# A change to a kernel

A Trainium2 kernel in raw Bass. Each change is traced through the code before it is run; then its result is given, and at the end why.

## The inputs

From the reference program:

~~~python
D_MODEL = 1024
BATCH = 1
SEQ = 256
DEPTH = 1
DEC_BATCH = 1
DEC_SEQ = 64
PAST_LEN = 128
CHUNK = 64
GLA_HEADS = 4
GLA_DK = D_MODEL // 2 // GLA_HEADS
GLA_DV = D_MODEL // GLA_HEADS
GLA_RANK = 16
GLA_GATE_NORM = 16.0
GLA_NORM_EPS = 1e-5
RWKV_HEAD = 64
RWKV_DIM = D_MODEL
RWKV_HEADS = RWKV_DIM // RWKV_HEAD
RWKV_W_RANK = 64
RWKV_A_RANK = 64
RWKV_G_RANK = 128
RWKV_GN_EPS = 64e-5
SSM_INNER = 2 * D_MODEL
SSM_HEADDIM = 64
SSM_HEADS = SSM_INNER // SSM_HEADDIM
SSM_GROUPS = 4
SSM_STATE = 128
SSM_CONV = 4
SSM_CONV_DIM = SSM_INNER + 2 * SSM_GROUPS * SSM_STATE
SSM_NORM_EPS = 1e-5
N_EXPERTS = 64
TOP_K = 8
N_EXPERT_GROUPS = 8
TOPK_GROUPS = 4
D_EXPERT = D_MODEL // 4
D_SHARED = D_EXPERT
ROUTED_SCALE = 2.5
MOE_BLOCK = 256
DN_ALPHA = (2.0 * DEPTH) ** 0.25
DN_BETA = (8.0 * DEPTH) ** -0.25
LN_EPS = 1e-5
N_GATE = 3 * D_MODEL
GLA_PROJ = 2 * GLA_HEADS * GLA_DK + 2 * GLA_HEADS * GLA_DV + GLA_RANK
SSM_PROJ = SSM_INNER + SSM_CONV_DIM + SSM_HEADS
~~~

The reference program's inputs, by name, type and shape:

~~~text
x_prompt: float32 [1, 256, 1024]
x_sample: float32 [1, 64, 1024]
state_gla: float32 [1, 1, 4, 128, 256]
state_rwkv: float32 [1, 1, 16, 64, 64]
state_rwkv_shift: float32 [1, 1, 1, 3328]
state_ssm: float32 [1, 1, 32, 64, 128]
state_ssm_conv: float32 [1, 1, 3, 3072]
ln_in_g: float32 [1024]
ln_in_b: float32 [1024]
w_in: float32 [1, 1024, 14640]
gla_wa2: float32 [1, 16, 512]
gla_ba: float32 [1, 512]
gla_norm_g: float32 [1, 256]
gla_wo: float32 [1, 1024, 1024]
rwkv_mu: float32 [1, 3328]
rwkv_w0: float32 [1, 1024]
rwkv_w2: float32 [1, 64, 1024]
rwkv_a0: float32 [1, 1024]
rwkv_a2: float32 [1, 64, 1024]
rwkv_g2: float32 [1, 128, 1024]
rwkv_k_k: float32 [1, 1024]
rwkv_k_a: float32 [1, 1024]
rwkv_r_k: float32 [1, 16, 64]
rwkv_ln_g: float32 [1, 1024]
rwkv_ln_b: float32 [1, 1024]
rwkv_wo: float32 [1, 1024, 1024]
ssm_conv_w: float32 [1, 4, 3072]
ssm_conv_b: float32 [1, 3072]
ssm_dt_bias: float32 [1, 32]
ssm_a_log: float32 [1, 32]
ssm_d: float32 [1, 32]
ssm_norm_g: float32 [1, 2048]
ssm_wo: float32 [1, 2048, 1024]
w_out: float32 [1, 1024, 1024]
ln1_g: float32 [1, 1024]
ln1_b: float32 [1, 1024]
w_router: float32 [1, 1024, 64]
router_bias: float32 [1, 64]
exp_w1: float32 [1, 64, 1024, 256]
exp_w3: float32 [1, 64, 1024, 256]
exp_w2: float32 [1, 64, 256, 1024]
sh_w1: float32 [1, 1024, 256]
sh_w3: float32 [1, 1024, 256]
sh_w2: float32 [1, 256, 1024]
ln2_g: float32 [1, 1024]
ln2_b: float32 [1, 1024]
~~~

## The kernel

This version passes the check below. Parts that the changes do not touch are left out, as marked.

~~~python
import concourse.bass as bass
from concourse import mybir
from contextlib import ExitStack
FP32 = mybir.dt.float32
I32 = mybir.dt.int32
ALU = mybir.AluOpType
ACT = mybir.ActivationFunctionType
AX = mybir.AxisListType
D = 1024
KT = D // 128
NTOK = 320
TT3 = 3
L = 64
NCH = NTOK // L
NPC = NCH - 1
HIST = 3
CW = HIST + L
T_RW = 0
T_MISC = 26
T_XBC = 27
T_Z = 51
T_GLA = 67
# ... lines 23 to 42 stand in the diff
C_ID, C_ONE, C_BLK, C_M2, C_ML, C_E, C_RST, C_LH, C_PM, C_SEL, C_TRI, C_IOTA = (
# ... lines 44 to 58 left out
def hybrid_layer(nc, io):
    ctx = ExitStack()
    with ctx:
        sems = {}
        def sem(name):
            if name not in sems:
                sems[name] = ctx.enter_context(nc.semaphore(name))
            return sems[name]
        ut = nc.dram_tensor("projected", (NT, 128, NCH, CW), FP32, kind="Internal").ap()
# ... lines 68 to 73 left out
        VEC = sb("feature_vectors", NV)
        HISTS = sb("history", NT, 2, HIST)
        H0 = sb("h0", TT3, D)
        H0T = sb("h0T", KT, NTOK)
        REGION = sb("region", 53100 - (NC + NV + NT * 6 + TT3 * D + KT * NTOK))
# ... lines 79 to 117 left out
        WR = take(RING, KT, 128)
        STG = take(RING, NCH, CW)
# ... lines 120 to 133 left out
        SHO, GLAST, GSL = take(2, 26), take(8), take(L)
        GATE, BVL, RN, ZERO = take(8, L), take(8, L), take(8, L), take(D)
        CV, CVO = take(RING, NCH, L), take(2, 24, HIST)
# ... lines 137 to 141 left out
        OMU = REGION[:, at[0] + 2048:at[0] + 2048 + T_MISC]
# ... lines 143 to 148 left out
        def quad_sum(b):
# ... lines 150 to 157 stand in the diff
            return STG[:, i, :, HIST + 32 * j:HIST + 32 * j + 32]
# ... lines 159 to 182 left out
        ROWS = [shaped(REGION[:, (24576 if k < 3 else 0) + k % 3 * 4096:][:, 0:4096], 4, D) for k in range(6)]
# ... lines 184 to 232 left out
        def unit_in(u, i):
            ring, _, n = unit_weights(u)
# ... lines 235 to 245 left out
        def sum_rows(e, k):
            t, w = k // 2, 128 if k < 4 else 64
            rw = ROWS[k][0:w]
# ... lines 249 to 273 left out
        GB = REGION[:, mixer_base + 2 * D + 176:mixer_base + 2 * D + 192]
# ... lines 275 to 281 left out
        def _(sp):
            x = io['x'].rearrange("t p d -> p t d")
            sp.dma_start(H0[:, 0, :], x[:, 0, :]).then_inc(sem("x_first_or_halves_in"), 16)
            sp.dma_start(H0[:, 1, :], x[:, 1, :]).then_inc(sem("x_rest_or_shared_in"), 16)
            sp.dma_start(H0[0:64, 2, :], x[0:64, 2, :]).then_inc(sem("x_last_or_values_or_router_in"), 16)
            def weights(m, i, first=False):
# ... lines 288 to 296 stand in the diff
            sp.dma_start(HISTS[:, :, :, :], io['hist']).then_inc(sem("vectors_in"), 16)
            def paired(p):
                ring, a = pair_weights(p)
                for k in range(2):
                    n = RING + 2 * p + k
# ... lines 302 to 308 stand in the diff
                sp.dma_start(LNB[:, k, :], io['lnv'][k:k + 1, :].to_broadcast([128, D])).then_inc(sem("ln_in"), 16)
            for k in range(2):
                sp.dma_start(LORA[64 * k:64 * k + 64], io['small_w'][64 * k:64 * k + 64, k * D:k * D + D]
                             ).then_inc(sem("small_w_in"), 16)
            sp.dma_start(G2, io['small_w'][:, 2 * D:3 * D]).then_inc(sem("small_w_in"), 16)
            def paired_out(p):
                for n in (RING + 2 * p, RING + 2 * p + 1):
# ... lines 316 to 325 stand in the diff
            def first_rows(a, e, landed):
                sp.dma_start(USS[:, 0, a:e], ut[a:e, :, 0, HIST:CW].rearrange("t p w -> p t w")).then_inc(sem(landed), 16)
# ... lines 328 to 330 left out
            for p in range(PAIRS):
                if p + 4 < PAIRS:
                    paired(p + 4)
                if p + 2 >= PAIRS:
                    for n in range(RING + 2 * (p + 2), RING + 2 * (p + 2) + 2):
                        weights(n // RING, n % RING)
                if p > 0:
                    paired_out(p - 1)
                if p == 5:
                    stored(10)
                    first_rows(0, 10, "rw_us0")
                if p == 9:
# ... lines 343 to 359 stand in the diff
                sp.wait_ge(sem("state_out"), 16 * (s + 1))
# ... lines 361 to 364 left out
            for s in range(2):
# ... lines 366 to 380 stand in the diff
                sp.dma_start(XC, ut[T_XBC:T_XBC + 24, :, c, HIST:CW].rearrange("t p w -> p t w")).then_inc(sem("conv_in"), 16)
            def dt_rows(c):
# ... lines 383 to 389 stand in the diff
            dt_rows(0)
            for n in range(N_S0, N_S0 + HEAD_S // 2):
                weights(n // RING, n % RING)
            state_out(1)
            for s in range(2):
                sp.dma_start(io['out_conv'][s], CVO[:, s]).then_inc(sem("last_rows_out"), 16)
            sp.wait_ge(sem("last_rows_out"), 64)
            for n in range(N_S0 + HEAD_S // 2, N_SSM):
                weights(n // RING, n % RING)
            for i in range(RING):
                sp.wait_ge(sem(f"store_done{i}"), 16 * (N_S0 // RING + 1))
            def z_rows(c):
                sp.wait_ge(sem("ss_z_free"), c + 1)
                sp.dma_start(UZ, ut[T_Z:T_Z + 16, :, c, HIST:CW].rearrange("t p w -> p t w")).then_inc(sem("ss_z_in"), 16)
# ... lines 404 to 413 left out
            sp.dma_start(io['out_ssm'][0], SN).then_inc(sem("state_out"), 16)
            sp.wait_ge(sem("state_out"), 48)
            sp.dma_start(SN, io['st_ssm']).then_inc(sem("state_in"), 16)
# ... lines 417 to 419 left out
            sp.dma_start(io['out_ssm'][1], SN).then_inc(sem("state_out"), 16)
            weights((N_GLA - 1) // RING, (N_GLA - 1) % RING)
            sp.wait_ge(sem("phase_over"), ENG * 3)
            sp.dma_start(WA2, io['small_w'][:, 3 * D:3 * D + 512]).then_inc(sem("small_w_in"), 16)
            for i in range(RING):
                sp.wait_ge(sem(f"store_done{i}"), 16 * ((T_GATE - 1 - i) // RING + 2))
            def gla(c):
                sp.wait_ge(sem("rows_free"), c + (NCH + 2))
                sp.dma_start(UA, ut[T_MISC, :, c, HIST:CW]).then_inc(sem("rows_in"), 16)
                sp.wait_ge(sem("gate_silu"), c + NCH)
                sp.dma_start(UG, ut[T_GLA:T_GLA + 24, :, c, HIST:CW].rearrange("t p w -> p t w")).then_inc(sem("rows_in"), 16)
                for f in range(FILL_G if c is not NPC else 0):
                    weights(c * (FILL_G // RING) + (N_GLA + f) // RING, (N_GLA + f) % RING)
            def gla_out(s):
                sp.wait_ge(sem("gl_state"), (NPC if s == 0 else NCH) + 1)
                sp.dma_start(io['out_gla'][s], SG).then_inc(sem("state_out"), 16)
# ... lines 436 to 439 left out
            def mixer_weights(d, q, done):
                sp.wait_ge(sem("tile_done"), done)
                sp.dma_start(WR[:, q, :, :], io['wo'][d, q, :, :, :]).then_inc(sem(f"weights_in{q}"), 16)
            def load_unit(u, done):
                d, q = unit_feature(u)
                ring, slots_of, _ = unit_weights(u)
                for k, i in enumerate(slots_of):
                    sp.wait_ge(sem("tile_done"), done[k])
                    sp.dma_start(ring[:, i, :, :], io['wo'][d + k, q, :, :, :]).then_inc(sem(unit_in(u, i)[0]), 16)
# ... lines 449 to 453 left out
            sp.dma_start(SG, io['st_gla']).then_inc(sem("state_in"), 16)
            for k, q in enumerate(MIX_ORDER[:3]):
                mixer_weights(1, q, NT + 1 + k)
            for k in range(2):
                sp.dma_start(LN1[:, k, :], io['lnv'][2 + k:3 + k, :].to_broadcast([128, D])).then_inc(sem("ln_in"), 16)
            gla_out(1)
            sp.wait_ge(sem("phase_over"), ENG * 4)
            for i in range(RING):
                sp.wait_ge(sem(f"store_done{i}"), 16 * ((NT + RING - 1 - i) // RING + 1))
            def gates(d, p):
                for g in range(3):
                    sp.dma_start(GT[:, 8 * g + d, :, :], ut[T_GATE + 8 * g + d, :, :, HIST:CW]).then_inc(sem(f"gates_in{p}"), 16)
# ... lines 466 to 475 left out
            for u in range(4, UNITS):
                if u == 8:
                    sp.wait_ge(sem("tile_done"), freed(5))
                    sp.dma_start(WOUT, io['w_out']).then_inc(sem("w_out_in"), 16)
# ... lines 480 to 485 left out
            sp.dma_start(WRT, io['w_router']).then_inc(sem("x_last_or_values_or_router_in"), 16)
            sp.dma_start(RB, io['router_bias'].to_broadcast([128, NE])).then_inc(sem("x_last_or_values_or_router_in"), 16)
            sp.wait_ge(sem("merged"), 8)
            sp.dma_start(slot[1][1], io['moe_w'][NE, :, :]).then_inc(sem("x_rest_or_shared_in"), 16)
            def up_weights(e, r, i):
                sp.dma_start(W13[r][i], io['moe_w'][e, :, 0:4096]).then_inc(sem(f"weights_in{r}"), 16)
            def down_weights(e, r, i):
                sp.dma_start(W2[r][i], io['moe_w'][e, :, 4096:6144]).then_inc(sem(DOWN_IN[r]), 16)
# ... lines 494 to 513 left out
            for k in range(2):
                sp.dma_start(LN2[:, k, :], io['lnv'][4 + k:5 + k, :].to_broadcast([128, D])).then_inc(sem("ln_in"), 16)
            def rows_in(k):
# ... lines 517 to 521 left out
                sp.dma_start(ROWS[k][0:128 if k < 4 else 64], rows).then_inc(sem(f"early_in_or_rows_in{k}"), 16)
# ... lines 523 to 544 left out
            for k, t in enumerate((1, 0)):
                sp.wait_ge(sem("scaled"), k + 1)
                sp.dma_start(io['out_y'][t], ACC[:, t, :]).then_inc(sem("y_out"), 16)
            sp.wait_ge(sem("scaled"), TT3)
            for h in range(2):
                sp.dma_start(io['out_y'][2, 0:64, 512 * h:512 * h + 512], head(ACC, h)[:, 2, 0:512]).then_inc(sem("y_out"), 16)
            sp.wait_ge(sem("y_out"), 16 * (TT3 + 1))
        @block.tensor
        def _(pe):
            mm, turned = nc.tensor.matmul, nc.tensor.transpose
# ... lines 555 to 561 stand in the diff
                if ks[-1] == KT - 1:
                    last.then_inc(sem("tile_done"), 1)
            def project(m, i):
                project_part(m, i, range(KT))
            def project_pair(m, p):
                pair = m * 4 + p
                u = p % 2
                ring, a = pair_weights(p)
# ... lines 570 to 577 left out
                for i in (a, b):
# ... lines 579 to 585 stand in the diff
                pe.wait_ge(sem("weights_summed"), pair + 1)
# ... lines 587 to 589 left out
                product(Z, lambda k: ring[:, a, KH + k, :], lambda k: H0H[:, KH + k, 0], True)
# ... lines 591 to 597 left out
            def first_part(i, cols):
                for k in range(KT):
                    last = mm(PS[:, 6 + i, cols], WR[:, i, k, :], H0T[:, k, cols], start=(k == 0), stop=(k == KT - 1))
                return last
            for t in range(2):
                pe.wait_ge(sem("h_ready"), t + 1)
                for k in range(KT):
# ... lines 605 to 618 stand in the diff
            for i in range(2):
# ... lines 620 to 623 left out
            with pe.Fori(0, PAIRS // 4) as m:
# ... lines 625 to 658 left out
            def values(c):
                pe.wait_ge(sem(f"rw_us{c % 2}"), rows_in_at(c))
                if c == 0:
                    pe.wait_ge(sem("x_last_or_values_or_router_in"), 32)
                heads(split(4), lambda j: USS[:, c % 2, 16 + j], lambda j: E, True, **full).then_inc(sem("rw_vtok"), 1)
            def variance(c):
                pe.wait_ge(sem("rw_copied"), c * 4 + 4)
                for x in range(2):
                    last = mm(bank(4 + x)[:, 256:512], BLK, in_two(SQ)[:, x], **full)
# ... lines 668 to 676 stand in the diff
                    fill(1, first)
# ... lines 678 to 694 left out
                for r in range(6):
# ... lines 696 to 709 left out
                    if r == 0:
                        fill(2, first)
                        pe.wait_ge(sem("rw_tok"), one)
# ... lines 713 to 724 stand in the diff
                        for j in range(8):
# ... lines 726 to 732 left out
                if c == NPC:
# ... lines 734 to 746 stand in the diff
                heads_onto(split(2), lambda j: BTOK[:, j], lambda j: SAS[:, j], True, False, True).then_inc(sem("rw_solved"), 1)
# ... lines 748 to 760 stand in the diff
                    pe.wait_ge(sem("small_w_in"), 48)
# ... lines 762 to 769 left out
            def ssm(c):
                def fill(f, ks=range(KT)):
                    project_part(c * (FILL_S // RING) + (N_SSM + f) // RING, (N_SSM + f) % RING, ks)
# ... lines 773 to 809 left out
                last.then_inc(sem("mixed"), 1)
# ... lines 811 to 834 left out
            def gla(c):
                def fill(f):
                    if c is not NPC:
                        project(c * (FILL_G // RING) + (N_GLA + f) // RING, (N_GLA + f) % RING)
# ... lines 839 to 852 left out
                if c is NPC:
                    pe.wait_ge(sem("tile_moved"), NT + 2)
# ... lines 855 to 879 left out
                last.then_inc(sem("mixed"), 1)
# ... lines 881 to 896 left out
            def merge_part(d, q, b):
                pe.wait_ge(sem(f"weights_in{q}"), d * 16 + 16 * ((NT + RING - 1 - q) // RING + 1))
# ... lines 899 to 949 left out
            pe.wait_ge(sem("x_last_or_values_or_router_in"), 64)
# ... lines 951 to 1044 left out
            def hidden(n, r, loads):
                pe.wait_ge(sem("x_left"), n + 2)
                pe.wait_ge(sem(f"weights_in{r}"), loads * 32 + 16 * mixer_loads(r))
# ... lines 1048 to 1139 left out
        def _(act):
            def a_(out, in_, f, **kw):
                return nc.scalar.activation(out, in_, f, **kw)
            act.dma_start(ID, io['consts'][:, C_ID:C_ID + 128]).then_inc(sem("ident_in"), 16)
            act.dma_start(GBR, io['lnv'][0:2, :].rearrange("r (k f) -> (r k) f", f=128)).then_inc(sem("ident_in"), 16)
# ... lines 1145 to 1150 left out
            for t in range(TT3):
# ... lines 1152 to 1155 left out
                for k in range(KT if t == 0 else KT // 2):
                    a_(H0T[:, k, t * 128:t * 128 + w], banks(2 * t, 2, KT, 128)[:, k, 0:w], ACT.Identity,
                       scale=GB[:, k:k + 1], bias=GB[:, KT + k:KT + k + 1])
                act.drain().then_inc(sem("h0T_ready"), 1)
                if t == 0:
                    nc.scalar.sem_inc(sem("tile_moved"), 2)
            act.wait_ge(sem("vectors_in"), 32)
            for i in range(RING):
# ... lines 1164 to 1193 stand in the diff
                act.drain().then_inc(sem("quad_kept"), 1)
            def edges(n):
                i = n % RING
# ... lines 1197 to 1215 stand in the diff
            for p in range(PAIRS):
# ... lines 1217 to 1238 left out
            def front_exp(c):
                act.wait_ge(sem("rw_cs"), c + 1)
                a_(G, CS, ACT.Exp, scale=-DECAY)
                a_(GI, CS, ACT.Exp, scale=DECAY)
                a_(GP, GP, ACT.Exp, scale=-DECAY)
# ... lines 1244 to 1250 stand in the diff
                a_(in_two(VS), pair(4), ACT.Copy)
                act.drain().then_inc(sem("ss_btm"), 1)
                fill(0)
                if ahead:
                    front_low(c + 1)
                fill(1)
                act.wait_ge(sem("rw_bktok"), one)
                a_(in_two(BTOK), pair(2), ACT.Copy)
                a_(in_two(KTOK), pair(2, 256), ACT.Copy)
                act.drain().then_inc(sem("rw_tok"), 1)
                for r in range(5):
                    act.wait_ge(sem("rw_inverse"), c * 6 + (r + 1))
                    if r in (0, 4):
                        a_(PTT[:, :, r // 4, :], w[:, :, r // 4], ACT.Copy)
# ... lines 1265 to 1272 stand in the diff
                        front_decay(c + 1)
                act.wait_ge(sem("rw_late"), one)
                act.wait_ge(sem("rw_gate"), one)
                a_(GATE, b[3], ACT.Copy)
                act.drain().then_inc(sem("rw_gated"), 1)
# ... lines 1278 to 1286 stand in the diff
                if n == PRE:
                    front_low(0)
                if n == PRE + 1:
                    front_decay(0)
                if n == PRE + 2:
# ... lines 1292 to 1303 left out
            nc.scalar.sem_inc(sem("ss_bcs"), 1)
# ... lines 1305 to 1310 left out
            def ssm(c):
                def fill(f):
                    move(c * (FILL_S // RING) + (N_SSM + f) // RING, (N_SSM + f) % RING)
# ... lines 1314 to 1350 left out
            def gla(c):
                def fill(f):
                    if c is not NPC:
                        move(c * (FILL_G // RING) + (N_GLA + f) // RING, (N_GLA + f) % RING)
# ... lines 1355 to 1386 left out
            def keep_unit(u, made, x, region):
                act.wait_ge(sem("quad"), 7 * (PAIRS + u) + made)
# ... lines 1389 to 1393 left out
            for u in range(UNITS):
                X, Z, W = (PS[:, 3 * (u % 2) + x, 0:160] for x in range(3))
                act.wait_ge(sem("quads_out"), PAIRS + u + 1)
# ... lines 1397 to 1427 left out
            nc.scalar.sem_inc(sem("x_left"), 1)
# ... lines 1429 to 1470 left out
        def _(dve):
# ... lines 1472 to 1525 left out
            dve.wait_ge(sem("x_last_or_values_or_router_in"), 16)
# ... lines 1527 to 1541 left out
            nc.vector.sem_inc(sem("token_sums"), 1)
# ... lines 1543 to 1545 left out
            nc.vector.sem_inc(sem("quads_out"), 2)
            def shift(n):
# ... lines 1548 to 1550 left out
                tt(out, STG[:, i, :, HIST - 1:CW - 1], now, sub)
                dve.drain()
                stt(out, out, VEC[:, V_MU + n:V_MU + n + 1], now, mul, add)
                dve.drain().then_inc(sem("tile_mixed"), 1)
            def quads(p):
                u, a, b = p % 2, 2 * (p % 2), 2 * (p % 2) + 1
# ... lines 1557 to 1562 stand in the diff
                for j in range(2):
                    tt(quad_out(b, j), kept(u, 2 + j), X, add)
                dve.wait_ge(sem("quad"), 7 * p + 7)
# ... lines 1566 to 1572 stand in the diff
            for n in range(RING):
                shift(n)
            for p in range(PAIRS):
                quads(p)
                for n in range(RING + 2 * p, min(RING + 2 * p + 2, T_MISC)):
                    paired_shift(n)
            meet(dve, 1)
            nc.vector.sem_inc(sem("rw_state"), 1)
            dve.wait_ge(sem("consts_in_or_rows_kept"), 16)
# ... lines 1582 to 1590 stand in the diff
                    if q:
                        dve.drain()
                    stt(CV[:, i], STG[:, i, :, q:q + L], tap(q), CV[:, i], mul, add)
                dve.drain().then_inc(sem("tile_mixed"), 1)
                nc.vector.sem_inc(sem(f"store_done{i}"), 16)
# ... lines 1596 to 1626 left out
            def front_bonus(c):
                dve.wait_ge(sem("rw_bonus"), c + 1)
                if c == 0:
                    dve.wait_ge(sem("x_last_or_values_or_router_in"), 32)
# ... lines 1631 to 1637 left out
            def rwkv(c, late, ahead):
# ... lines 1639 to 1645 left out
                if not late:
                    front_bonus(0)
# ... lines 1648 to 1657 stand in the diff
                       bank(k2, 4, 128), over(M2, 4, 0, 128), mul)
# ... lines 1659 to 1669 left out
                if late:
                    late_root(0)
                dve.wait_ge(sem("rw_scores"), c * 3 + 3)
# ... lines 1673 to 1682 stand in the diff
                    if rd > 1:
                        dve.wait_ge(sem("rw_inverse"), c * 6 + rd)
# ... lines 1685 to 1688 left out
                    if rd == 0 and late:
# ... lines 1690 to 1698 stand in the diff
                        front_sums(c + 1)
                    if rd == 4 and ahead:
# ... lines 1701 to 1707 left out
                if ahead:
                    front_keys(c + 1)
# ... lines 1710 to 1716 stand in the diff
                tt(in_two(SS), in_two(SS), pair(2), add)
# ... lines 1718 to 1721 left out
                dve.tensor_copy(in_two(YS), pair(0))
# ... lines 1723 to 1737 stand in the diff
            tt(SQ, KK, KK, mul)
# ... lines 1739 to 1743 left out
            convolve(PRE + 1)
# ... lines 1745 to 1769 left out
            nc.vector.sem_inc(sem("ss_z_free"), 1)
# ... lines 1771 to 1787 left out
            def late(c):
# ... lines 1789 to 1794 left out
            def ssm(c):
# ... lines 1796 to 1820 left out
                dve.wait_ge(sem("mixed"), one)
# ... lines 1822 to 1831 left out
                nc.vector.sem_inc(sem("ss_z_free"), 1)
# ... lines 1833 to 1858 left out
            nc.vector.sem_inc(sem("rows_free"), 1)
            nc.vector.sem_inc(sem("gl_out"), 1)
# ... lines 1861 to 1885 left out
                dve.wait_ge(sem("mixed"), NCH + one)
# ... lines 1887 to 2058 left out
            nc.vector.sem_inc(sem("shared_free"), 2)
# ... lines 2060 to 2089 left out
            for t in range(2):
# ... lines 2091 to 2093 left out
                nc.vector.sem_inc(sem("shared_free"), 1)
# ... lines 2095 to 2099 left out
            nc.vector.sem_inc(sem("shared_free"), 1)
            nc.vector.sem_inc(sem("y_left"), 1)
            nc.vector.sem_inc(sem("y_right"), 1)
            nc.vector.sem_inc(sem("rows_out"), 2)
# ... lines 2104 to 2145 left out
            def turned_back(p):
                ts(OH[:, p].rearrange("p a b -> p (a b)")[:, 0:NTOK], CON[:, C_IOTA:C_IOTA + NTOK], TKI[:, p:p + 1],
# ... lines 2148 to 2154 stand in the diff
                for i in range(2):
# ... lines 2156 to 2159 left out
                    dve.tensor_copy(INFOF[:, t, :, i, 2], VEC[:, V_TOK8 + t:V_TOK8 + t + 1].to_broadcast([128, len(FETCHED)]))
# ... lines 2161 to 2165 left out
            for n in range(NP):
# ... lines 2167 to 2169 left out
                if n + 2 in FETCHED:
                    nc.vector.sem_inc(sem("onehot"), 1)
# ... lines 2172 to 2206 left out
            with dve.If(more > 0):
                dve.memset(ROWS[0][:, 0, :], 0.0)
                dve.drain().then_inc(sem("cleared"), 1)
                with dve.Fori(0, NP) as m:
                    for b in range(NBLK - 1):
                        n = m * (NBLK - 1) + (NP + b)
                        onehot(m, b % 2, b + 1)
                        x_step(n, b % 2, True, True)
# ... lines 2215 to 2221 stand in the diff
            dve.drain()
# ... lines 2223 to 2242 left out
        def _(pool):
            ptt, mul, add, sub = pool.tensor_tensor, ALU.mult, ALU.add, ALU.subtract
            flat = lambda x: x.rearrange("p a b -> p (a b)")
            def weight_sums(p):
                u = p % 2
                ring, a = pair_weights(p)
                b = a + 1
                S1, S2, S3, S4 = (flat(WSUM[u][:, x]) for x in range(4))
                A11, A12, A21, A22 = (flat(ring[:, i, k * KH:k * KH + KH, :]) for i in (a, b) for k in range(2))
                for i in (a, b):
# ... lines 2253 to 2259 stand in the diff
                ptt(S3, A11, A21, sub)
# ... lines 2261 to 2278 left out
            nc.gpsimd.sem_inc(sem("rows_free"), 1)
# ... lines 2280 to 2297 left out
                pool.drain()
# ... lines 2299 to 2323 stand in the diff
                rwkv(c, True, True)
# ... lines 2325 to 2351 left out
            nc.gpsimd.sem_inc(sem("token_sums"), 1)
            for q, done in ((2, NT + 5), (3, NT + 7), (1, NT + 8)):
                if q == 1:
                    for i in range(RING):
                        pool.wait_ge(sem(f"store_done{i}"), 16 * ((NT + RING - 1 - i) // RING + 1))
# ... lines 2357 to 2359 left out
                nc.gpsimd.sem_inc(sem("token_sums"), 1)
            last_slot = pool.to_reg(SLOTS - 1)
            def scatter(m, p, n):
                pool.wait_ge(sem("y_left"), n + 2)
                pool.wait_ge(sem("y_right"), n + 2)
                nc.gpsimd.sem_inc(sem("rows_taken"), 1)
# ... lines 2366 to 2371 left out
                nc.gpsimd.sem_inc(sem("rows_out"), 1)
# ... lines 2373 to 2385 left out
            with pool.If(more > 0):
                pool.wait_ge(sem("tokens"), TT3)
                nc.gpsimd.sem_inc(sem("rows_out"), 2)
# ... lines 2389 to 2436 left out
    a['w_in'] = np.ascontiguousarray(_tiles(wp, 128))
# ... lines 2438 to 2494 left out
def kernel(**inputs):
# ... lines 2496 to 2501 left out
    io = {k: nc.dram_tensor(k, v.shape, _mybir.dt.from_np(v.dtype), kind="ExternalInput").ap() for k, v in a.items()}
    for n, s in _OUTS:
        io['out_' + n] = nc.dram_tensor('out_' + n, s, _mybir.dt.float32, kind="ExternalOutput").ap()
# ... lines 2505 to 2508 left out
    rw = r['out_rwkv'].reshape(2, 2, 64, 8, 64).transpose(0, 3, 1, 4, 2).reshape(2, 16, 64, 64)
# ... lines 2510 to 2517 left out
~~~

## The check

Each version is built for the chip and then run in the instruction-level simulator with its race detector on. The run must end, and the outputs must be finite and agree with the reference within bounds. A version can fail by a data race, a semaphore race, a deadlock, NaN or inf, wrong values, a read of memory that it has not written, or a refusal by the build. The simulator fills memory that was never written with NaN and refuses most reads of bytes that still belong to an earlier tile. The race detector takes semaphore waits and drains, with what follows from them, as order. Queue order serves between TensorE's matmuls and transposes, except in the row-tile case below; on another engine it does not order a compute instruction's write after an earlier compute instruction's read, whatever the distance. It also counts as data races, when nothing orders them, two engines on one PSUM bank and 32-partition quadrant, reads included; two matmuls from different row tiles of one tiling mode into one bank and quadrant; and two Pool instructions in which different Q7 cores both read or both write the same 16 partitions, the cores being counted from each operand's start partition. A wait on an engine's compute instruction covers its earlier compute instructions. Most reads of SBUF or PSUM bytes last written under another tensor's name are refused, padding included.

## Change 1, to the kernel above

~~~diff
--- before.py
+++ after.py
@@ -23,20 +23,34 @@
 T_GATE = 91
 NT = 115
 RING = 4
-PRE = 28
+PRE = 36
 PAIRS = (PRE - RING) // 2
 UNITS = 12
 UNIT_ORDER = (0, 2, 3, 1)
 GATE_OF = (8, 0, 16, 16)
-HEAD_R, FILL = 4, 8
+HEAD_R = 4
+FILLS = (6, 6, 6, 7, 7)
 HEAD_S, FILL_S = 4, 4
 HEAD_G, FILL_G = 3, 4
 N_RW = PRE + HEAD_R
-N_S0 = N_RW + NCH * FILL
+STARTS = [N_RW + sum(FILLS[:c]) for c in range(NCH)]
+N_S0 = N_RW + sum(FILLS)
 N_SSM = N_S0 + HEAD_S
 N_G0 = N_SSM + NCH * FILL_S
 N_GLA = N_G0 + HEAD_G
 assert N_GLA + NPC * FILL_G == NT and N_S0 >= T_GLA and N_G0 >= T_GATE
+FIRST_IN = 16 * (PRE // RING - PAIRS // 4)
+MIXED = [PRE, PRE + 1, *(STARTS[c] + f for c in range(NCH) for f in range(4 if c < 3 else 5))]
+assert len(MIXED) == T_Z - T_XBC
+def _order():
+    others = iter([*range(T_Z, NT)])
+    conv = iter(range(T_XBC, T_Z))
+    rw = [n if n < 16 else n + 8 if n < 18 else n - 2 for n in range(T_MISC)]
+    return [*rw, T_MISC, *(next(conv) if n in MIXED else next(others) for n in range(T_MISC + 1, NT))]
+TILE = _order()
+assert sorted(TILE) == list(range(NT)) and TILE[N_S0:] == list(range(N_S0, NT))
+def mixed_until(n):
+    return sum(1 for m in MIXED if m < n and m % RING == n % RING)
 V_MU, V_W0, V_A0, V_KK, V_KA, V_RK, V_LNG, V_LNB = 0, 26, 34, 42, 50, 58, 66, 74
 V_BA, V_GNG, V_CW, V_CB, V_SNG, V_DSK, V_DTB, V_ALOG, V_TOK8 = 82, 86, 88, 184, 208, 224, 240, 241, 242
 NV = 245
@@ -150,8 +164,6 @@
             return shaped(PS[:, b, 0:NTOK // 2], NCH, L // 2)
         def kept(u, x):
             return KEPT[:, u, x].rearrange("p (c w) -> p c w", c=NCH)
-        def head_row(n):
-            return n if n < 16 or n >= T_MISC else n + 8 if n < 18 else n - 2
         def pair_weights(p):
             return (EARLY, WR)[p // 2 % 2], 2 * (p % 2)
         def quad_out(i, j):
@@ -288,9 +300,9 @@
                 n = m * RING + i
                 if not first:
                     sp.wait_ge(sem("tile_done"), n - RING + 1)
-                sp.dma_start(WR[:, i, :, :], io['w_in'][n, :, :, :]).then_inc(sem(f"weights_in{i}"), 16)
+                sp.dma_start(WR[:, i, :, :], io['w_in'][TILE[n], :, :, :]).then_inc(sem(f"weights_in{i}"), 16)
             for i in range(RING):
-                nc.sync.sem_inc(sem(f"weights_in{i}"), 48)
+                nc.sync.sem_inc(sem(f"weights_in{i}"), FIRST_IN - 16)
                 weights(0, i, first=True)
             sp.dma_start(CON[:, 128:], io['consts'][:, 128:]).then_inc(sem("consts_in_or_rows_kept"), 16)
             sp.dma_start(VEC[:, :], io['vecs']).then_inc(sem("vectors_in"), 16)
@@ -302,7 +314,7 @@
                     if p > 1:
                         sp.wait_ge(sem("tile_done"), n - 2 * RING + 1)
                     landed = f"early_in_or_rows_in{a + k}" if ring is EARLY else f"weights_in{a + k}"
-                    sp.dma_start(ring[:, a + k, :, :], io['w_in'][head_row(n), :, :, :]).then_inc(sem(landed), 16)
+                    sp.dma_start(ring[:, a + k, :, :], io['w_in'][TILE[n], :, :, :]).then_inc(sem(landed), 16)
             for p in range(2):
                 paired(p)
             for k in range(2):
@@ -316,10 +328,10 @@
                     i = n % RING
                     if n < T_MISC:
                         sp.wait_ge(sem("tile_mixed"), n + 1)
-                        sp.dma_start(ut[head_row(n), :, :, HIST:CW], CV[:, i]).then_inc(sem(f"store_done{i}"), 16)
-                    elif n < T_XBC:
+                        sp.dma_start(ut[TILE[n], :, :, HIST:CW], CV[:, i]).then_inc(sem(f"store_done{i}"), 16)
+                    else:
                         sp.wait_ge(sem("tile_moved"), n + 3)
-                        sp.dma_start(ut[n, :, :, :], STG[:, i, :, :]).then_inc(sem(f"store_done{i}"), 16)
+                        sp.dma_start(ut[TILE[n], :, :, :], STG[:, i, :, :]).then_inc(sem(f"store_done{i}"), 16)
             def stored(e):
                 for i in range(RING):
                     sp.wait_ge(sem(f"store_done{i}"), 16 * ((e - 1 - i) // RING + 2))
@@ -343,17 +355,18 @@
                     stored(18)
                     first_rows(10, 16, "rw_us0")
                     first_rows(24, 26, "rw_us0")
+                if p == 13:
+                    stored(T_MISC)
+                    first_rows(16, 24, "x_last_or_values_or_router_in")
             paired_out(PAIRS - 1)
-            stored(T_MISC)
-            first_rows(16, 24, "x_last_or_values_or_router_in")
             def chunk_rows(c):
                 if c > 1:
                     sp.wait_ge(sem("rw_ops"), c - 1)
                     sp.wait_ge(sem("rw_vtok"), c - 1)
                 sp.dma_start(USS[:, c % 2], ut[0:26, :, c, HIST:CW].rearrange("t p w -> p t w")).then_inc(sem(f"rw_us{c % 2}"), 16)
             def fill_weights(c, fs):
-                for f in fs:
-                    weights(c * (FILL // RING) + (N_RW + f) // RING, (N_RW + f) % RING)
+                for n in (STARTS[c] + f for f in fs):
+                    weights(n // RING, n % RING)
             def state_out(s):
                 sp.wait_ge(sem("rw_state"), NPC + 1 + s)
                 sp.dma_start(io['out_rwkv'][s], SS).then_inc(sem("state_out"), 16)
@@ -366,15 +379,15 @@
                 sp.dma_start(io['out_shift'][s], SHO[:, s]).then_inc(sem("last_rows_out"), 16)
             for c in range(NPC - 1):
                 chunk_rows(c + 1)
-                fill_weights(c, range(FILL))
+                fill_weights(c, range(FILLS[c]))
                 clear_rows(c)
             sp.wait_ge(sem("slots_zero"), 16 * (SLOTS // 128))
             chunk_rows(NPC)
-            fill_weights(NPC - 1, range(FILL))
+            fill_weights(NPC - 1, range(FILLS[NPC - 1]))
             fill_weights(NPC, range(RING))
             state_out(0)
             sp.dma_start(SS, io['st_rwkv']).then_inc(sem("state_in"), 16)
-            fill_weights(NPC, range(RING, FILL))
+            fill_weights(NPC, range(RING, FILLS[NPC]))
             def conv_rows(c):
                 if c > 0:
                     sp.wait_ge(sem("ss_bcs"), c + 1)
@@ -383,7 +396,7 @@
                 sp.wait_ge(sem("rows_free"), c + 1)
                 sp.dma_start(UM, ut[T_MISC, :, c, HIST:CW]).then_inc(sem("rows_in"), 16)
             for i in range(RING):
-                sp.wait_ge(sem(f"conv_stored{i}"), 16 * (24 // RING))
+                sp.wait_ge(sem(f"conv_stored{i}"), 16 * mixed_until(NT + (i - NT) % RING))
             sp.wait_ge(sem("rw_ops"), NCH)
             sp.wait_ge(sem("rw_vtok"), NCH)
             conv_rows(0)
@@ -555,7 +568,7 @@
             def project_part(m, i, ks):
                 n = m * RING + i
                 if ks[0] == 0:
-                    pe.wait_ge(sem(f"weights_in{i}"), (m + 1) * 16)
+                    pe.wait_ge(sem(f"weights_in{i}"), max((m + 1) * 16, FIRST_IN))
                     pe.wait_ge(sem("tile_moved"), RING + 2 if n in (PRE, PRE + 1) else n + 1)
                 for k in ks:
                     last = mm(PS[:, 6 + i % 2, 0:NTOK], WR[:, i, k, :], H0T[:, k, :], start=(k == 0), stop=(k == KT - 1))
@@ -579,7 +592,7 @@
                     if p < 2:
                         pe.wait_ge(sem(f"early_in_or_rows_in{i}"), m * 16 + 16)
                     else:
-                        pe.wait_ge(sem(f"weights_in{i}"), m * 16 + 80)
+                        pe.wait_ge(sem(f"weights_in{i}"), m * 16 + (FIRST_IN + 16))
                 pe.wait_ge(sem("quads_out"), pair + 1)
                 product(X, lambda k: ring[:, a, k, :], lambda k: H0H[:, k, 0], True)
                 product(Z, lambda k: ring[:, b, KH + k, :], lambda k: TSUM[:, 3, k], True)
@@ -605,14 +618,14 @@
                     last = turned(bank(2 * t + k // 4, 4, 128)[:, k % 4], H0[:, t, k * 128:k * 128 + 128], ID)
                 last.then_inc(sem("h_turned"), 1)
             pe.wait_ge(sem("tile_moved"), 2)
-            pe.wait_ge(sem("weights_in0"), 64)
+            pe.wait_ge(sem("weights_in0"), FIRST_IN)
             first_part(0, slice(0, 128))
             pe.wait_ge(sem("h_ready"), TT3)
             for k in range(KT):
                 last = mm(bank(4 + k // 4, 4, 128)[:, k % 4, 0:64], H0[0:64, 2, k * 128:k * 128 + 128], ID[0:64, 0:64],
                           start=True, stop=True)
             last.then_inc(sem("h_turned"), 1)
-            pe.wait_ge(sem("weights_in1"), 64)
+            pe.wait_ge(sem("weights_in1"), FIRST_IN)
             first_part(1, slice(0, 128))
             pe.wait_ge(sem("h0T_ready"), EVICTED)
             pe.wait_ge(sem("consts_in_or_rows_kept"), 16)
@@ -668,9 +681,10 @@
                 last.then_inc(sem("rw_solved"), 1)
             def rwkv(c, ahead):
                 def fill(f, ks=range(KT)):
-                    project_part(c * (FILL // RING) + (N_RW + f) // RING, (N_RW + f) % RING, ks)
+                    n = STARTS[c] + f
+                    project_part(n // RING, n % RING, ks)
                 first, second = range(KT // 2), range(KT // 2, KT)
-                one = c + 1
+                one, seven, final = c + 1, FILLS[c] == 7, FILLS[c] - 1
                 fill(0)
                 if c == 0:
                     front_bonus(0)
@@ -713,12 +727,12 @@
                         if ahead:
                             front_lora(c + 1)
                         fill(2, second)
-                    if r in (1, 2):
-                        fill(2 + r)
-                    if r == 3:
-                        fill(5, first)
+                    if r == 1:
+                        fill(3, range(KT) if seven else first)
+                    if r == 2:
+                        fill(4 if seven else 3, first if seven else second)
                     if r == 4:
-                        fill(5, second)
+                        fill(4, second if seven else first)
                     if r == 3 and ahead:
                         front_norms(c + 1)
                     if r == 3:
@@ -734,13 +748,14 @@
                     pe.wait_ge(sem("state_in"), 16)
                 pe.wait_ge(sem("gl_v"), c * 2 + 1)
                 heads_onto(split(4), lambda j: AR[:, j, 0], lambda j: SS[:, j], False, False, True).then_inc(sem("rw_solved"), 1)
-                fill(6, first)
+                if seven:
+                    fill(5, first)
                 pe.wait_ge(sem("rw_tt"), one)
                 heads_onto(split(0), lambda j: SS[:, j], lambda j: AR[:, j, 1], False, True, False).then_inc(sem("gl_v"), 1)
                 pe.wait_ge(sem("rw_copied"), c * 4 + 1)
                 heads(split(4), lambda j: TT[:, j], lambda j: XS[:, j], True, **full).then_inc(sem("rw_solved"), 1)
                 heads_onto(split(2), lambda j: KTOK[:, j], lambda j: VS[:, j], True, True, False)
-                fill(6, second)
+                fill(5 if seven else 4, second)
                 pe.wait_ge(sem("gl_v"), c * 2 + 2)
                 heads_onto(split(0), lambda j: VS[:, j], lambda j: SK[:, j, 1], True, False, False)
                 pe.wait_ge(sem("rw_copied"), c * 4 + 2)
@@ -748,13 +763,13 @@
                 heads_onto(split(0), lambda j: SAS[:, j], lambda j: SB[:, j, 1], True, False, True).then_inc(sem("rw_solved"), 1)
                 if ahead:
                     front_bonus(c + 1)
-                fill(7, range(KT) if ahead else first)
+                fill(final, range(KT) if ahead else first)
                 pe.wait_ge(sem("rw_copied"), c * 4 + 3)
                 mm(bank(3), BLK, YS.rearrange("p a b -> p (a b)"), **full).then_inc(sem("rw_solved"), 1)
                 if ahead:
                     values(c + 1)
                 else:
-                    fill(7, second)
+                    fill(final, second)
             for n in range(PRE, N_RW):
                 project(n // RING, n % RING)
                 if n == PRE + 1:
@@ -1164,30 +1179,27 @@
                 nc.scalar.sem_inc(sem(f"store_done{i}"), 16)
             def move(m, i, out=True):
                 n = m * RING + i
-                mixed = isinstance(n, int) and T_XBC <= n < T_XBC + 24
+                mixed = n in MIXED
                 act.wait_ge(sem("tile_done"), n + 1)
                 act.wait_ge(sem(f"store_done{i}"), (m + 1) * 16)
                 src = bank(6 + i % 2, NCH, L, n=NTOK)
-                a_(STG[:, i, 1:NPC, 0:HIST], src[:, 0:NPC - 1, L - HIST:L], ACT.Copy)
-                a_(STG[:, i, 0:NCH:NPC, 0:HIST], HISTS[:, n, :, :], ACT.Copy)
+                if mixed or n < T_MISC:
+                    a_(STG[:, i, 1:NPC, 0:HIST], src[:, 0:NPC - 1, L - HIST:L], ACT.Copy)
+                    a_(STG[:, i, 0:NCH:NPC, 0:HIST], HISTS[:, TILE[n], :, :], ACT.Copy)
                 a_(STG[:, i, :, HIST:CW], src, ACT.Copy)
                 if mixed:
-                    k = n - T_XBC
+                    k = TILE[n] - T_XBC
                     a_(CVO[:, :, k, :], src[:, NPC - 1:NCH, L - HIST:L], ACT.Copy)
-                    if k >= RING:
-                        act.wait_ge(sem(f"conv_stored{i}"), k // RING * 16)
+                    if mixed_until(n) > 0:
+                        act.wait_ge(sem(f"conv_stored{i}"), mixed_until(n) * 16)
                     a_(CV[:, i], src, ACT.Identity, scale=VEC[:, V_CW + 72 + k:V_CW + 73 + k], bias=VEC[:, V_CB + k:V_CB + k + 1])
-                elif isinstance(n, int) and n < T_MISC:
+                elif n < T_MISC:
                     a_(SHO[:, :, n], src[:, NPC - 1:NCH, L - 1], ACT.Copy)
                 act.drain().then_inc(sem("tile_moved"), 1)
                 if mixed or not out:
                     return
-                if isinstance(n, int) and n < T_MISC:
-                    act.wait_ge(sem("tile_mixed"), n + 1)
-                    act.dma_start(ut[n, :, :, HIST:CW], CV[:, i]).then_inc(sem(f"store_done{i}"), 16)
-                    return
                 act.wait_ge(sem("tile_moved"), n + 3)
-                act.dma_start(ut[n, :, :, :], STG[:, i, :, :]).then_inc(sem(f"store_done{i}"), 16)
+                act.dma_start(ut[TILE[n], :, :, :], STG[:, i, :, :]).then_inc(sem(f"store_done{i}"), 16)
             def keep(p, made, x, region):
                 act.wait_ge(sem("quad"), 7 * p + made)
                 a_(kept(p % 2, x), region, ACT.Copy)
@@ -1197,19 +1209,15 @@
                 act.wait_ge(sem(f"store_done{i}"), (n // RING + 1) * 16)
                 src = STG[:, i, :, HIST:CW]
                 a_(STG[:, i, 1:NPC, 0:HIST], src[:, 0:NPC - 1, L - HIST:L], ACT.Copy)
-                a_(STG[:, i, 0:NCH:NPC, 0:HIST], HISTS[:, head_row(n), :, :], ACT.Copy)
-                if n >= T_XBC:
-                    k = n - T_XBC
-                    a_(CVO[:, :, k, :], src[:, NPC - 1:NCH, L - HIST:L], ACT.Copy)
-                    a_(CV[:, i], src, ACT.Identity, scale=VEC[:, V_CW + 72 + k:V_CW + 73 + k], bias=VEC[:, V_CB + k:V_CB + k + 1])
-                elif n < T_MISC:
-                    row = head_row(n)
-                    a_(SHO[:, :, row], src[:, NPC - 1:NCH, L - 1], ACT.Copy)
-                    a_(CV[:, i], src, ACT.Copy, scale=OMU[:, row:row + 1])
+                a_(STG[:, i, 0:NCH:NPC, 0:HIST], HISTS[:, TILE[n], :, :], ACT.Copy)
+                row = TILE[n]
+                a_(SHO[:, :, row], src[:, NPC - 1:NCH, L - 1], ACT.Copy)
+                a_(CV[:, i], src, ACT.Copy, scale=OMU[:, row:row + 1])
             def paired_edges(p):
                 act.wait_ge(sem("quads_out"), p + 3)
                 for n in (RING + 2 * p, RING + 2 * p + 1):
-                    edges(n)
+                    if n < T_MISC:
+                        edges(n)
                 act.drain().then_inc(sem("tile_moved"), 2)
             for n in range(RING):
                 move(n // RING, n % RING, False)
@@ -1244,7 +1252,8 @@
                 act.drain().then_inc(sem("rw_exp"), 1)
             def rwkv(c, late, ahead):
                 def fill(f):
-                    move(c * (FILL // RING) + (N_RW + f) // RING, (N_RW + f) % RING)
+                    n = STARTS[c] + f
+                    move(n // RING, n % RING)
                 one, w = c + 1, banks(0, 2, 8, 2, L)
                 a_(GSL, GS, ACT.Copy)
                 act.wait_ge(sem("rw_vtok"), one)
@@ -1265,8 +1274,10 @@
                     else:
                         a_(PTT, w, ACT.Copy)
                     act.drain().then_inc(sem("rw_lva"), 1)
-                    if r < 3:
-                        fill(2 + r)
+                    if r == 0:
+                        fill(2)
+                    if r == (1 if FILLS[c] == 7 else 2):
+                        fill(3)
                     if r == 0 and late:
                         root(TA, "rw_varc", c, "rw_rstd")
                     if r == 1 and ahead:
@@ -1278,9 +1289,7 @@
                 if ahead:
                     root(RN, "rw_ssc", c + 2, "rw_rn")
                     front_exp(c + 1)
-                fill(5)
-                fill(6)
-                for f in range(7, FILL):
+                for f in range(4, FILLS[c]):
                     fill(f)
             for n in range(PRE, N_RW):
                 move(n // RING, n % RING)
@@ -1557,6 +1566,9 @@
                 X, Z, W = (quad_sum(3 * u + x) for x in range(3))
                 dve.wait_ge(sem("quad"), 7 * p + 4)
                 dve.wait_ge(sem("quad_kept"), 4 * p + 1)
+                for n in (RING + 2 * p, RING + 2 * p + 1):
+                    if n - RING >= T_MISC:
+                        dve.wait_ge(sem(f"store_done{n % RING}"), (n // RING + 1) * 16)
                 tt(quad_out(a, 0), kept(u, 0), Z, add)
                 dve.wait_ge(sem("quad"), 7 * p + 6)
                 dve.wait_ge(sem("quad_kept"), 4 * p + 4)
@@ -1566,7 +1578,7 @@
                 tt(quad_out(a, 1), kept(u, 1), W, add)
                 dve.drain().then_inc(sem("quads_out"), 1)
             def paired_shift(n):
-                i, row = n % RING, head_row(n)
+                i, row = n % RING, TILE[n]
                 dve.wait_ge(sem("tile_moved"), n + 3)
                 stt(CV[:, i], STG[:, i, :, HIST - 1:CW - 1], VEC[:, V_MU + row:V_MU + row + 1], CV[:, i], mul, add)
                 dve.drain().then_inc(sem("tile_mixed"), 1)
@@ -1582,9 +1594,7 @@
             b = [bank(k, 8, L) for k in range(6)]
             rows = lambda c, k: USS[:, c % 2, 8 * k:8 * k + 8]
             def convolve(n):
-                if not T_XBC <= n < T_XBC + 24:
-                    return
-                i, k = n % RING, n - T_XBC
+                i, k = n % RING, TILE[n] - T_XBC
                 tap = lambda q: VEC[:, V_CW + 24 * q + k:V_CW + 24 * q + k + 1]
                 dve.wait_ge(sem("tile_moved"), n + 3)
                 for q in range(3):
@@ -1648,10 +1658,7 @@
                 dve.drain().then_inc(sem("rw_ops"), 1)
                 dve.tensor_copy(GLAST, G[:, :, L - 1])
                 if late:
-                    convolve(N_RW + c * FILL - 2)
                     late_variance(c - 1)
-                else:
-                    convolve(N_RW - 2)
                 dve.wait_ge(sem("rw_scores"), c * 3 + 1)
                 for k2 in range(2):
                     tt(SB[:, 4 * k2:4 * k2 + 4].rearrange("p a b c -> p a (b c)"),
@@ -1673,10 +1680,6 @@
                 w = banks(0, 2, 8, 2, L)
                 dve.tensor_copy(in_two(PSK[:, 0]), pair(4))
                 dve.drain().then_inc(sem("rw_psk"), 1)
-                if c > 0:
-                    convolve(N_RW + c * FILL - 1)
-                else:
-                    convolve(N_RW - 1)
                 for rd in range(5):
                     i = (rd + 1) % 2
                     dve.wait_ge(sem("rw_power"), c * 5 + (rd + 1))
@@ -1690,9 +1693,9 @@
                         late_root(1)
                         dve.drain().then_inc(sem("rw_varc"), 1)
                     if rd == 0:
-                        convolve(N_RW + c * FILL)
-                    elif rd in (2, 3):
-                        convolve(N_RW + c * FILL + rd - 1)
+                        convolve(STARTS[c])
+                    if rd == 2 and FILLS[c] == 7:
+                        convolve(STARTS[c] + 1)
                     if rd == 1 and ahead:
                         front_rates(c + 1)
                     if rd == 3 and ahead:
@@ -1710,7 +1713,7 @@
                 dve.wait_ge(sem("rw_solved"), c * 6 + 2)
                 dve.tensor_copy(in_two(SAS), pair(4))
                 dve.drain().then_inc(sem("rw_copied"), 1)
-                convolve(N_RW + c * FILL + 3)
+                convolve(STARTS[c] + (2 if FILLS[c] == 7 else 1))
                 dve.wait_ge(sem("rw_solved"), c * 6 + 3)
                 if c == NPC:
                     dve.wait_ge(sem("state_in"), 16)
@@ -1723,15 +1726,14 @@
                 if ahead:
                     front_bonus(c + 1)
                 dve.drain().then_inc(sem("rw_copied"), 1)
-                for f in (4, 5):
-                    convolve(N_RW + c * FILL + f)
+                for f in (3, 4) if FILLS[c] == 7 else (2, 3):
+                    convolve(STARTS[c] + f)
                 dve.wait_ge(sem("rw_solved"), c * 6 + 5)
                 stt(YS, b[3], -1.0 / 64, YS, mul, add)
                 dve.drain()
                 tt(SQ, YS, YS, mul)
                 dve.drain().then_inc(sem("rw_copied"), 1)
-            for n in range(PRE - 1, PRE + 1):
-                convolve(n)
+            convolve(PRE)
             dve.wait_ge(sem("rw_us0"), rows_in_at(0))
             tt(KK, rows(0, 1), vec(V_KK, 8, L), mul)
             dve.drain()
@@ -2148,7 +2150,7 @@
                    None, ALU.is_equal)
                 dve.drain().then_inc(sem("turned_back"), 1)
             def add_rows(k):
-                dve.wait_ge(sem(f"early_in_or_rows_in{k}"), 96)
+                dve.wait_ge(sem(f"early_in_or_rows_in{k}"), 16 * (PAIRS // 4 + 3))
                 sum_rows(dve, k)
             onehot(1, 1, 0)
             for t in range(TT3):
@@ -2215,7 +2217,7 @@
                         hid_step(n)
                         y_step(n, b % 2)
                 for k in range(6):
-                    dve.wait_ge(sem(f"early_in_or_rows_in{k}"), 112 if k < 4 else 16)
+                    dve.wait_ge(sem(f"early_in_or_rows_in{k}"), 16 * (PAIRS // 4 + 4) if k < 4 else 16)
                     sum_rows(dve, k)
                 for t in range(TT3):
                     stats(t)
@@ -2253,7 +2255,7 @@
                     if ring is EARLY:
                         pool.wait_ge(sem(f"early_in_or_rows_in{i}"), p // 4 * 16 + 16)
                     else:
-                        pool.wait_ge(sem(f"weights_in{i}"), p // 4 * 16 + 80)
+                        pool.wait_ge(sem(f"weights_in{i}"), p // 4 * 16 + FIRST_IN + 16)
                 if p > 1:
                     pool.wait_ge(sem("quad"), 7 * p - 7)
                 ptt(S1, A21, A22, add)
@@ -2299,25 +2301,20 @@
             def rwkv(c, late, ahead):
                 pool.wait_ge(sem("rw_ops"), c + 1)
                 if late:
-                    store(N_RW + c * FILL - 2)
                     pool.wait_ge(sem("rw_solved"), 6 * c)
-                else:
-                    store(N_RW - 2)
                 if ahead:
                     front_squares(c + 1)
-                store(N_RW + c * FILL - 1)
                 if late:
-                    store(N_RW + c * FILL)
+                    store(STARTS[c])
                     late_out(c - 1)
                 pool.tensor_copy(BVL, BV)
                 pool.drain().then_inc(sem("rw_late"), 1)
-                for f in range(1 if late else 0, 6):
-                    store(N_RW + c * FILL + f)
+                for f in range(1 if late else 0, 5 if FILLS[c] == 7 else 4):
+                    store(STARTS[c] + f)
             def store(n):
-                if T_XBC <= n < T_XBC + 24:
-                    pool.wait_ge(sem("tile_mixed"), n)
-                    pool.dma_start(ut[n, :, :, HIST:CW], CV[:, n % RING]).then_inc(sem(f"conv_stored{n % RING}"), 16)
-            for n in range(PRE - 1, PRE + 2):
+                pool.wait_ge(sem("tile_mixed"), TILE[n])
+                pool.dma_start(ut[TILE[n], :, :, HIST:CW], CV[:, n % RING]).then_inc(sem(f"conv_stored{n % RING}"), 16)
+            for n in (PRE, PRE + 1):
                 store(n)
             rwkv(0, False, True)
             for c in range(1, NPC):
~~~

### Trace

1. Hunks in order.
 - Constants: `PRE` 28→36, so `PAIRS` 12→16. `FILLS` replaces `FILL`; `FIRST_IN`, `MIXED`, `TILE` and `mixed_until` are new; `head_row` goes.
 - SP: loads and stores go through `TILE`, with preload `FIRST_IN - 16`. `stored(T_MISC)` and `first_rows(16, 24, ...)` move to `p == 13`. Fill ranges and the `conv_stored` totals change.
 - PE: `FIRST_IN` thresholds, and fills spread over the rounds differently.
 - ACT: `move` writes history only for mixed tiles or n < 26. `paired_edges` calls `edges` only for n < 26.
 - DVE: `quads` gains a `store_done` wait; convolutions are renumbered; `early_in_or_rows_in` totals change.
 - Pool: weight threshold and store list.

2. Constants. N_RW = 40, STARTS = 40, 46, 52, 58, 65, sum(FILLS) = 32, N_S0 = 72, N_SSM = 76, N_G0 = 96, N_GLA = 99, and 99 + 16 = 115. MIXED is 36, 37, 40-43, 46-49, 52-55, 58-62, 65-69, which makes 24. Positions 27..71 number 45; less 24 leaves 21 others, 51..71, so TILE[72] = 72. All asserts hold.

3. Does `weights_in` stay on count? FIRST_IN = 16*(9-4) = 80: preload 64 plus the first load 16. WR pairs 2,3,6,7,10,11,14,15 give four loads per slot, 144 in all, and the load of n = 36 makes 160 = (9+1)*16. In the pair loop m = 0 waits for 96, which matches. EARLY gets four loads per slot, and the totals moved from 16*(3+3) to 16*(4+3). Uses in unprinted lines cannot be checked.

4. Convolutions. `tile_mixed` is 26 after the shifts, so the first convolution brings 27 = TILE[36], and `store` waits for `TILE[n]`. DVE convolves 4 tiles per six-fill chunk and 5 per seven-fill chunk, in order, and Pool stores the same list. The `conv_stored` totals by slot are 6, 7, 6, 5, sum 24. n = 62 in slot 2 waits for 42, 46, 54, 58, so 64, and 58 is convolved at rd 0 of the same chunk. The count closes.

5. Could the fills deadlock? With seven, PE `fill(6)` needs the move of fill 4, which ACT makes right after `front_exp`; the old final fill needed ACT's first move there too, fill 5. With six, `fill(5)` needs the move of fill 3, made at r == 2. In chunk 4, n = 69 loads after `state_out(0)`, whose rw_state count of NPC + 1 comes at the end of chunk 3. No cycle in the printed lines.

6. History columns. For n >= 26 unmixed tiles `ut[TILE[n], :, :, :]` stores stale but initialised columns 0..2. Printed readers take `HIST:CW` only. Harmless.

7. STG reuse in pairs. For n = 30 the new DVE wait is `(n // RING + 1) * 16` = 128 on store_done2: initial 16 plus stores 2, 6, 10, 14, 18, 22, 26 is 16 + 112. It covers the DMA that reads STG for n = 26, and sits ahead of the first `quad_out`. For n = 26..29 the previous occupant was stored from CV, so STG needs no DMA wait; ACT's read is ordered by tile_moved.

8. SP order for deadlock: at p = 14 `weights` for 36 waits for tile 32. Pair 14 on PE needs quads(12), which waits for no store. quads(13) needs the stores of 26 and 27, issued at p = 12; quads(15) needs 30 and 31, issued at p = 14 after pair 14. No cycle appears.

9. The removed `edges` calls carried a wait: `act.wait_ge(sem(f"store_done{i}"), (n // RING + 1) * 16)`. For n = 26 that was 112, so store 22 had landed before tile_moved rose and SP issued store 26. What replaces it? In `quads` the condition `n - RING >= T_MISC` is false for n = 26, 27, 28, 29. `paired_out` waits only for `tile_moved` n + 3, which now follows quads_out alone. Hence stores 22 and 26 (slot 2), 23 and 27 (slot 3), 24 and 28 (slot 0), 25 and 29 (slot 1) may be in flight together on one semaphore.

10. Does any wait need the smaller count? At `p == 13`, after `paired_out(12)` has issued 28 and 29, SP runs `stored(T_MISC)`: `16 * ((e - 1 - i) // RING + 2)`, e = 26. Slot 0: 25//4 + 2 = 8, so 128 = initial 16 plus seven stores 0..24. Store 28 is already issued and raises store_done0 too. Slot 2: 23//4 + 2 = 7, so 112, with store 26 issued. Slots 1 and 3 stand alike: 128 against 29, 112 against 27.

11. Could another wait have ordered them? quads(13) waits store_done2 >= 128, a full total, but SP's `paired_out(12)` needs only quads(12). `stored(18)` at p = 9 covers tiles below 18. ACT's last `edges`, n = 25, waits for store 21. Nothing printed makes store 22..25 complete before 26..29 are issued or before the wait at p == 13.

12. Both DMAs come from SP; does its queue order them? The Trainium skill on DMA bandwidth and descriptors states that completion is not FIFO per issuing engine and that two DMAs in flight sharing one semaphore let a wait pass before the first has fully landed. So 128 on store_done0 can be met by part of store 24 plus part of store 28. `first_rows(16, 24, ...)` then reads ut rows 16..23, which TILE[18..25] write, possibly before they land.

13. Remaining: the value-row semaphore counts 16 + 16 = 32, matching PE and DVE. The earlier write of USS rows 16..23 rests on a layout that is left out. 

14. Weighing: numbering, convolution and weight counts close. The open fault is the `store_done` wait at p == 13, satisfiable by different stores' increments because the skipped `edges` wait no longer separates them. The unordered read of ut is its consequence, so the forecast is a semaphore race, with a data race on ut as second choice.

Verdict before the run: it fails with a semaphore race (chance of passing: 22 in 100).

### Result

The version failed with a semaphore race.

~~~text
SemaphoreRace: SP (I-204) waits for semaphore $117 store_done0 >= 128, which can be met by SP (I-191) (incremented it to 128) and also by SP (I-199) (incremented it to 144): on hardware the wait may pass after either.
~~~

## Trying a fix

Steps 9 to 12 found this fault: SP's `stored(T_MISC)` wait for `store_done0` at 128 can be met by I-191, store 24, or I-199, store 28, the one reaching 144. Extending the DVE wait to tiles 26 to 29 restores the order before `quads_out`, on all four slots.

~~~diff
--- before.py
+++ after.py
@@ -1568,5 +1568,5 @@
                 dve.wait_ge(sem("quad_kept"), 4 * p + 1)
                 for n in (RING + 2 * p, RING + 2 * p + 1):
-                    if n - RING >= T_MISC:
+                    if n >= T_MISC:
                         dve.wait_ge(sem(f"store_done{n % RING}"), (n // RING + 1) * 16)
                 tt(quad_out(a, 0), kept(u, 0), Z, add)
~~~

`quads(11)` now waits for stores 22 and 23, and `quads(12)` for 24 and 25, before `quads_out` lets `tile_moved` rise and SP issue 26 to 29. Increments past 112 or 128 then follow those counted. SP issues the awaited stores at p = 10 and 11, needing no `quads` result later than `quads(9)` and `quads(10)`, so no cycle appears. The left-out layout under the earlier read into USS rows 16 to 23, and faults hidden so far, remain the risk. Chance of passing: 77 in 100.

The patched version passed the check.

The run confirms that the longer DVE wait removes the race, and the check found no second fault; the patched version was not run on a chip. It cures the fault. `quads(11)` and `quads(12)` give up overlap with the stores of 22 to 25, which read `CV` and not the `STG` slots being written. ACT's `paired_edges` could have kept the wait instead. The forecast's doubt about `USS` was a guess at left-out lines.

## Why change 1 failed

A wait for a count is safe when each increment that it did not count comes after the wait, or after the increments that it counted. The increment of store 28 met neither condition: the message names it beside that of store 24 as able to meet the wait. The Trainium skill's DMA page gives the same hazard: DMAs sharing a semaphore can fill a count before the earlier one lands. Before the change each paired tile went through `edges`, whose wait held back `tile_moved`, and so the slot's next store. The change skips `edges` from tile 26 on, while its new wait in `quads` begins only at tile 30. On a chip `first_rows(16, 24, ...)` could read stale `ut` rows (not run).

The trace in hindsight. Step 9 decided it, by asking what the skipped `edges` wait had ordered, and steps 10 to 12 hold as well. The second fault named, an early read of `ut`, follows from the same wait and is closed in the patched version, where the stores up to 25 must land first. That pass also settles, for the simulator and the branches that it ran only, the doubts left on omitted lines: the unseen weight totals of step 3 and the earlier write of `USS` in step 13. The deadlock checks of steps 5 and 8 agree with it too.

To carry over. When a change skips a helper for some tiles of a ring, list the semaphore waits inside it, then check each later wait on that slot's DMA semaphore for a newer DMA on the same semaphore whose increment is ordered neither after that wait nor after the increments that it counts.
